# A change to a kernel

A Trainium2 kernel in raw Bass. Each change is traced through the code before it is run; then its result is given, and at the end why.

## The inputs

From the reference program:

~~~python
D_MODEL = 1024
BATCH = 1
SEQ = 256
DEPTH = 1
D_MIX = D_MODEL
ATTN_HEAD_DIM = 64
ATTN_HEADS = (D_MIX // 2) // ATTN_HEAD_DIM
ATTN_KV_HEADS = 2
ATTN_WIDTH = ATTN_HEADS * ATTN_HEAD_DIM
ATTN_KV_WIDTH = ATTN_KV_HEADS * ATTN_HEAD_DIM
WINDOW = 128
BLOCK = 128
ROPE_THETA = 10000.0
GLA_HEADS = 4
GLA_WIDTH = D_MIX - ATTN_WIDTH
GLA_DV = GLA_WIDTH // GLA_HEADS
GLA_DK = GLA_DV // 2
GLA_QK_WIDTH = GLA_HEADS * GLA_DK
GLA_GATE_RANK = 16
GLA_GATE_TAU = 16.0
GLA_CHUNK = 64
D_FF = 2816
PLE_DIM = 256
EPS = 1e-6
IN_SIZES = (ATTN_WIDTH, ATTN_KV_WIDTH, ATTN_KV_WIDTH,
            GLA_QK_WIDTH, GLA_QK_WIDTH, GLA_WIDTH, GLA_GATE_RANK, GLA_WIDTH)
D_IN = sum(IN_SIZES)
DEPTH_2 = 2
N_AB_LAYERS = (DEPTH_2 + 1) // 2
N_C_LAYERS = DEPTH_2 // 2
M_HEADS = 4
M_QK_DIM = 64
M_V_DIM = 128
M_CHUNK = 64
GATE_SOFTCAP = 15.0
G_HEADS = 4
G_K_DIM = 128
G_V_DIM = 128
G_CHUNK = 64
SHORT_CONV = 4
C_HEADS = 8
C_K_DIM = D_MODEL // C_HEADS
C_V_DIM = D_MODEL // C_HEADS
C_CHUNK = 32
def setup_inputs(seed=0):
    out = dict(first_inputs(seed))
    for name, value in second_inputs(seed + 1).items():
        if name != "x":
            out[name + "_2"] = value
    return out
def setup_inputs(seed=0):
    import zlib
    import numpy as np
    out = dict(_drawn_inputs(seed))
    spreads = {}
    factors = {'q_norm': 6.104,
     'k_norm': 5.215,
     'attn_sinks': 31.34,
     'ple_gate_norm': 3.801,
     'ffn_conv_b_2': 2.739}
    for name, (base, spread) in spreads.items():
        noise = np.random.default_rng([zlib.crc32(name.encode()), seed]).standard_normal(out[name].shape)
        drawn = base * np.exp(spread * noise) if base else spread * noise
        out[name] = __import__('jax').numpy.asarray(drawn.astype(out[name].dtype))
    for name, factor in factors.items():
        out[name] = (out[name] * factor).astype(out[name].dtype)
    return out
~~~

## The kernel

This version passes the check below. Parts that the changes do not touch are left out, as marked.

~~~python
from contextlib import ExitStack
import numpy as np
import concourse.bass as bass
from concourse import mybir
F32 = mybir.dt.float32
F32R = mybir.dt.float32r
U32 = mybir.dt.uint32
ALU = mybir.AluOpType
ACT = mybir.ActivationFunctionType
AX_X = mybir.AxisListType.X
P = 128
SEQ = 256
NT = SEQ // P
D = 1024
# ... lines 15 to 25 left out
PARTS = [("ffn0", 3 * GROUPS), ("mix0", 10), ("mix0o", 4), ("ffn1", 3 * GROUPS), ("emb", 1), ("ple", 4),
         ("ab", 15), ("abo", 4), ("ffn2", 3 * GROUPS), ("hg", 16), ("hgo", 4), ("ffn3", 3 * GROUPS)]
# ... lines 28 to 49 left out
class Steps:
# ... lines 51 to 57 left out
    def did(self, engine, name):
        assert name not in self.made, name
        self.count[engine] = self.count.get(engine, 0) + 1
        self.made[name] = (f"{engine}_done", self.count[engine])
        return self.sem(f"{engine}_done"), 1
    def after(self, name):
        if self.numbered is None:
            return self.sem("pe_done"), 1
        s, n = self.numbered[name]
        return self.sem(s), n
def build(nc, A, out, numbered, stop=None):
    const_at, _ = shape_constants()
    ctx = ExitStack()
    with ctx:
        steps = Steps(nc, ctx, numbered)
        after = steps.after
# ... lines 74 to 82 left out
        hidh = sb("hidh", [P, 2, 2, SEQ], F32R)
# ... lines 84 to 88 left out
        zero_r = sb("zero_r", [P, P], F32R)
        arena = sb("arena", [P, 13824])
        psum = ctx.enter_context(nc.psum_tensor("psum", [P, 8, BANK], F32))
# ... lines 92 to 100 left out
        def bank(b, a=0, n=BANK):
            return psum[:, b, a:a + n]
# ... lines 103 to 129 left out
        GAINS = [("ffn0", [A["ffn1_norm"][0]], "ffn0.n11"), ("mix0", [A["mix_norm"][0]], "mix0.n11"),
                 ("ffn1", [A["ffn2_norm"][0]], "ffn1.n11"), ("emb", [A["ple_norm"][0]], "emb.e1"),
                 ("ple", [A["ple_gate_norm"][0]], "ple.n11"),
                 ("ab", [ng[0, 0]], "ab.n11"), ("abh", [A["ab_m_norm_2"][0], A["ab_g_norm_2"][0]], "ab.last"),
                 ("abp", [ng[0, 1]], "abo.p11"),
                 ("ffn2", [ng[0, 2]], "ffn2.n11"), ("ffn2p", [ng[0, 3]], "ffn2.p11"),
                 ("hg", [ng[1, 0]], "hg.n11"), ("hgh", [A["c_norm_2"][0]], "hg.last"), ("hgp", [ng[1, 1]], "hgo.p11"),
                 ("ffn3", [ng[1, 2]], "ffn3.n11"), ("ffn3p", [ng[1, 3]], "ffn3.p11")]
# ... lines 138 to 141 left out
        def pool_gain(pool, name):
            n, _ = gain_at[name]
# ... lines 144 to 160 left out
        FFN = SWIGLU + CONVFF
# ... lines 162 to 173 left out
        def sp_gate_up(sp, s, i, n, g):
            wg, wu, _ = FFN[n]
# ... lines 176 to 204 left out
        def split_hi(act, p, shape=(4, 512), i=0):
# ... lines 206 to 209 left out
            r, hi, _ = piece_of(p, shape)
            nc.scalar.activation(hi, r, ACT.Copy).then_inc(hi_done, 1)
        def split_lo(dve, p, shape=(4, 512), i=0):
# ... lines 213 to 218 left out
        def three(pe_out, sh, sl, mh, ml, start, stop):
            nc.tensor.matmul(pe_out, sh, mh, start=start, stop=False, skip_group_check=True)
            nc.tensor.matmul(pe_out, sh, ml, start=False, stop=False, skip_group_check=True)
            return nc.tensor.matmul(pe_out, sl, mh, start=False, stop=stop, skip_group_check=True)
        def pe_turn(pe, X, t, b, to, tile, ready):
            pe.wait_ge(*after(ready))
            for c in range(4):
                last = nc.tensor.transpose(bank(to, c * P, P), tile[:, t, b * BANK + c * P:b * BANK + c * P + P], ident)
# ... lines 227 to 230 left out
        def act_turn(act, X, t, b, at):
            src, hi, _ = turned(t, b, at)
# ... lines 233 to 249 left out
        ADD = {"ffn0": 0.5, "mix0o": 1.0, "ffn1": 0.5}
        POST = {"abo": "abp", "ffn2": "ffn2p", "hgo": "hgp", "ffn3": "ffn3p"}
        TILE_FIRST = ("mix0", "ple", "ab")
# ... lines 253 to 257 left out
        def turn_bank(X, t, b):
            return (4 if X == "hg" else 0) + 2 * t + b
# ... lines 260 to 272 left out
        def act_between(act, prev, X):
# ... lines 274 to 277 left out
            def gate(t, b):
                act.wait_ge(*product_ready(prev, t, b))
                nc.scalar.activation(cut(sgm, t, b), bank(2 * t + b), ACT.Sigmoid).then_inc(*steps.did("act", f"ple.g{t}{b}"))
# ... lines 281 to 285 left out
            if prev != "ple":
# ... lines 287 to 304 left out
            elif X in TILE_FIRST:
                if prev == "ple":
# ... lines 307 to 310 left out
                if prev != "ple":
                    act_rstd(act, X, "ss", 0)
                if prev == "ple":
                    gate(1, 0)
                first_pieces(split_hi, act, X, (2,))
                if prev != "ple":
                    squares(1, 0)
                turn(0, 0)
                if prev == "ple":
                    gate(1, 1)
                if X == "ple":
                    act.wait_ge(used, 2 * first_slot["ple"])
                turn(0, 1)
                if prev == "ple":
                    squares(1, 0)
                first_pieces(split_hi, act, X, (3,))
                squares(1, 1)
                if prev != "ple":
# ... lines 329 to 362 left out
        def pool_between(pool, prev, X):
            if prev != "ple":
# ... lines 365 to 369 left out
                nc.gpsimd.tensor_scalar(m, total[:, 2 * t:2 * t + 1], EPS, None, ALU.add).then_inc(*steps.did("pool", f"{X}.ssm{t}"))
                pool.wait_ge(*after(f"{X}.ss{t}1"))
                pool.wait_ge(*after(f"{X}.ssm{t}"))
                nc.gpsimd.tensor_tensor(m, m, total[:, 2 * t + 1:2 * t + 2], ALU.add).then_inc(*steps.did("pool", f"{X}.ssn{t}"))
                pool.wait_ge(*after(f"{X}.ssn{t}"))
                nc.gpsimd.tensor_tensor(m, m, half_power[:, 0:1], ALU.pow).then_inc(*steps.did("pool", f"{X}.ssr{t}"))
        def dve_between(dve, prev, X):
            post = prev in POST
            def product_gain(t, b):
                g = gain_of(dve, POST[prev])
                dve.wait_ge(*after(f"{prev}.ps{t}{b}"))
                nc.vector.tensor_tensor(cut(nrm, t, b), bank(2 * t + b), g[:, b * BANK:b * BANK + BANK], ALU.mult)\
                    .then_inc(*steps.did("dve", f"{prev}.p{t}{b}"))
            def gated(t, b):
                dve.wait_ge(*after(f"ple.g{t}{b}"))
                nc.vector.tensor_tensor(cut(sgm, t, b), cut(sgm, t, b), cut(emb, t, b), ALU.mult).then_inc(*steps.did("dve", f"ple.m{t}{b}"))
            def add(t, b):
                hh = cut(h, t, b)
                if prev in ADD:
                    dve.wait_ge(*product_ready(prev, t, b))
                    last = nc.vector.scalar_tensor_tensor(hh, bank(2 * t + b), ADD[prev], hh, ALU.mult, ALU.add)
                elif post:
                    dve.wait_ge(*after(f"{prev}.psr{t}"))
                    dve.wait_ge(*after(f"{prev}.p{t}{b}"))
                    last = nc.vector.scalar_tensor_tensor(hh, cut(nrm, t, b), row_sums(prev)[1][:, t:t + 1], hh, ALU.mult, ALU.add)
                else:
                    gated(t, b)
                    dve.wait_ge(*after(f"ple.m{t}{b}"))
                    last = nc.vector.tensor_tensor(hh, hh, cut(sgm, t, b), ALU.add)
                last.then_inc(*steps.did("dve", f"{prev}.h{t}{b}"))
            def normed(t, b):
                g = gain_of(dve, X)
                dve.wait_ge(*after(f"{X}.ssr{t}"))
                nc.vector.scalar_tensor_tensor(cut(nrm, t, b), cut(h, t, b), row_sums(X)[1][:, t:t + 1],
                                               g[:, b * BANK:b * BANK + BANK], ALU.mult, ALU.mult)\
                    .then_inc(*steps.did("dve", f"{X}.n{t}{b}"))
            def turn(t, b):
                dve_turn(dve, X, t, b, turn_bank(X, t, b))
            if post:
                product_gain(0, 0)
                product_gain(0, 1)
                add(0, 0)
                add(0, 1)
                if X:
                    normed(0, 0)
                    normed(0, 1)
                product_gain(1, 0)
                add(1, 0)
                product_gain(1, 1)
                add(1, 1)
                if X:
                    turn(0, 0)
            elif X in TILE_FIRST:
                add(0, 0)
                add(0, 1)
                normed(0, 0)
                normed(0, 1)
                add(1, 0)
                first_pieces(split_lo, dve, X, (2,))
# ... lines 429 to 437 stand in the diff
                return
            elif prev == "x":
                normed(0, 0)
                normed(0, 1)
                normed(1, 0)
                normed(1, 1)
                for t, b in BANKS:
                    turn(t, b)
                return
            else:
                add(0, 0)
                add(0, 1)
                normed(0, 0)
                normed(0, 1)
                add(1, 0)
                add(1, 1)
                turn(0, 0)
            if X:
                normed(1, 0)
                normed(1, 1)
                turn(1, 0)
                turn(0, 1)
                turn(1, 1)
        EARLY_TURN = {"ffn0": 2, "mix0o": 2, "ffn1": 2, "ple": 3}
        def pe_turn_first(pe, X):
            for b in range(2):
                pe_turn(pe, X, 0, b, turn_bank(X, 0, b), nrm, f"{X}.n0{b}")
# ... lines 465 to 490 stand in the diff
                    if k % 2 == 0:
                        wait_turned(pe, X, k // 2)
                    piece(1, k)
        def wait_turned(pe, X, b):
            pe.wait_ge(*after(f"{X}.xl1{b}"))
        def pe_piece(pe, p, hi, lo, start, i=0, tile=None):
            pe.wait_ge(lo_done, p + 1 + 2 * RING * i)
            wh, wl = weights(p, 1, D)
            for t, b in BANKS:
                if tile in (None, t):
                    tok, col = slice(t * P, t * P + P), slice(b * BANK, b * BANK + BANK)
                    last = three(bank(2 * t + b), hi[:, tok], lo[:, tok], wh[:, 0, col], wl[:, 0, col], start=start, stop=False)
            if tile != 0:
                last.then_inc(used, 1)
        def pe_last_pieces(pe, X, p, parts, split=(), ready={}):
            following = dict(steps_of).get(X)
            early = EARLY_TURN.get(X) if following else None
            rest = [n for n in range(len(parts)) if n not in split]
            order = [(0, b, n) for b in range(2) for n in split]
            order += [(0, b, n) for b in range(2) for n in rest]
            order += [(1, b, n) for b in range(2) for n in range(len(parts))]
            waited = set()
            for t, b, n in order:
                if n not in waited:
                    waited.add(n)
                    if n in ready:
                        pe.wait_ge(*ready[n])
                    pe.wait_ge(lo_done, p + n + 1)
                if (t, b, n) == (1, 1, early):
                    pe_turn_first(pe, following)
                hi, lo = parts[n]
                tok, col = slice(t * P, t * P + P), slice(b * BANK, b * BANK + BANK)
                wh, wl = weights(p + n, 1, D)
                last = three(bank(2 * t + b), hi[:, tok], lo[:, tok], wh[:, 0, col], wl[:, 0, col],
                             start=False, stop=(n == len(parts) - 1))
                if (t, b) == (1, 1):
                    last.then_inc(used, 1)
                elif n == len(parts) - 1:
                    last.then_inc(*steps.did("pe", f"{X}.acc{t}{b}"))
        def pe_out(pe, part, k, tile=None):
            if k == 0 and tile is None:
                wait_turned(pe, part, 0)
            pe_piece(pe, 2 * first_slot[part] + k, xh[:, k, :], xl[:, k, :], k == 0, tile=tile)
        def pe_out_last(pe, part):
            wait_turned(pe, part, 1)
            first = 4
            for k in range(4, first):
                pe_out(pe, part, k)
            pe_last_pieces(pe, part, 2 * first_slot[part] + first, [(xh[:, k, :], xl[:, k, :]) for k in range(first, 8)])
        def pe_unit(pe, p, rows=(), columns=(), shape=(4, 512), which=(0, 1, 2, 3), tile=None):
            for k in which:
                pe.wait_ge(lo_done, p + k + 1)
                wh, wl = weights(p + k, shape[0] // 2, shape[1])
                for kk in range(2):
                    kc = 2 * k + kk
                    for c0, c1, outs, starts in rows:
                        for t in range(NT) if tile is None else (tile,):
                            tok = slice(t * P, t * P + P)
                            last = three(outs[t], xh[:, kc, tok], xl[:, kc, tok], wh[:, kk, c0:c1], wl[:, kk, c0:c1],
# ... lines 550 to 579 left out
        def pe_down(pe, n, g, q, p, i):
            pe.wait_ge(hid_lo, g + n * GROUPS + 1)
            for c in range(2):
                pe_piece(pe, p + c, hidh[:, q, c, :], hidl[:, q, c, :], False, i)
        def pe_ffn(pe, n):
# ... lines 585 to 588 left out
            for b in range(4):
                nc.tensor.matmul(bank(b), zero_r[:, :], xh[:, 0:2, :], start=True, stop=True, skip_group_check=True)
# ... lines 591 to 603 left out
            pe_last_pieces(pe, X, b + 10, [(hidh[:, q, c, :], hidl[:, q, c, :]) for q in (1, 0) for c in range(2)],
# ... lines 605 to 607 left out
        def act_hidden(act, n, g, q, p, i):
            G0 = n * GROUPS
            first = isinstance(g, int) and g == 0
            act.wait_ge(used, p + 2 * RING * i - (0 if first else 2))
# ... lines 612 to 645 left out
        def act_hid_hi(act, n, g, q, p, i):
# ... lines 647 to 649 left out
            nc.scalar.activation(hidh[:, q], hp[:, q], ACT.Copy).then_inc(hid_hi, 1)
        def dve_hid_lo(dve, n, g, q):
            dve.wait_ge(hid_hi, g + n * GROUPS + 1)
            nc.vector.tensor_tensor(hidl[:, q], hp[:, q], hidh[:, q].bitcast(F32), ALU.subtract).then_inc(hid_lo, 1)
        def act_ffn(act, n, following):
# ... lines 655 to 681 left out
            first_pieces(split_hi, act, following, (0, 1))
            if n == 1:
                act_turn_p(act)
        def dve_ffn(dve, n, following):
# ... lines 686 to 712 left out
            first_pieces(split_lo, dve, following, (0, 1))
# ... lines 714 to 717 left out
        def more_pieces(split, eng, st):
            if st in ("ple", "ab"):
                first_pieces(split, eng, st, (4, 5))
        def first_pieces(split, eng, st, which):
            for k in which if st in stages else ():
                if st in ("ple", "ab"):
                    first, shape = (2 * first_slot["emb"], (2, D)) if st == "ple" else (2 * first_slot["ab"], (8, 16))
                    split(eng, first + k, shape if k < 2 else (4, 512) if st == "ab" else (2, D))
                else:
                    split(eng, 2 * first_slot[st] + k)
# ... lines 728 to 742 left out
        PROJ = {
            "mix0": [unit(w_in, (AQ, AK)), unit(w_in, (AK, GK)), unit(w_in, (GK, GV), (GR, GO)),
# ... lines 745 to 747 left out
            "ple": wide(w_ple),
            "abo": wide(A["ab_w_out_2"][0]),
            "hgo": wide(A["c_w_out_2"][0]),
            "ab": [[((8, 16), [((ALL, ALL, slice(8 * m, 8 * m + 8)), ab_in.rearrange("(k p) n -> p k n", p=P)[:, :, a:a + 8])
# ... lines 752 to 754 left out
            "hg": [unit(c_in, (n, n + 512)) for n in (1024, 0, 1536, 512, 2048, 3072, 3584, 2560)],
# ... lines 756 to 775 left out
        def pe_a_proj(pe):
            X = "mix0"
# ... lines 778 to 785 left out
        def act_a_rows(act):
            act.wait_ge(used, piece_at("mix0", 2))
# ... lines 788 to 963 left out
        def act_g_q(act):
            act.wait_ge(used, piece_at("mix0", 2))
            nc.scalar.activation(gq, bank(4), ACT.Copy, scale=0.125).then_inc(*steps.did("act", "g.q"))
        def dve_g_k(dve):
            dve.wait_ge(used, piece_at("mix0", 3))
            nc.vector.tensor_copy(gk, bank(5)).then_inc(*steps.did("dve", "g.k"))
            nc.vector.tensor_copy(glrT, psum[0:16, 6, 0:256]).then_inc(*steps.did("dve", "g.rT"))
        def pe_g_v(pe, which):
            pe.wait_ge(*after("a.kn"))
            pe_unit(pe, piece_at("mix0", 3), rows=[(0, 512, [bank(3), bank(7)], (True, True))], which=which)
        def act_g_v(act):
            act.wait_ge(used, piece_at("mix0", 4))
# ... lines 976 to 978 left out
        def pe_g_gate(pe, which):
            pe.wait_ge(*after("g.v1"))
            pe_unit(pe, piece_at("mix0", 4), rows=[(0, 512, [bank(3), bank(7)], (True, True))], which=which)
        def pe_g_alpha(pe):
            pe.wait_ge(*after("g.rT"))
            for c in range(2):
                last = nc.tensor.matmul(bank(6, c * 256, 256), gate_up[:, c * P:c * P + P], glrT, start=(c == 0), stop=True,
                                        skip_group_check=True)
# ... lines 987 to 1006 left out
                part = slice(c * 256, c * 256 + 256)
                nc.vector.tensor_tensor_scan(gb[:, part], ones.broadcast_to([P, 256]), la[:, part], 0.0, ALU.mult, ALU.add)\
                    .then_inc(*steps.did("dve", f"g.cum{c}"))
            dve.wait_ge(*after("g.cum1"))
            nc.vector.tensor_scalar(gb, gb, 1.0 / 16.0, None, ALU.mult).then_inc(*steps.did("dve", "g.b"))
        def dve_level_x(dve, X, n, half, b, e, ready):
            blocks = lambda a: a.rearrange("p (m r) -> p m r", r=2 * half)
            left, right = slice(0, half), slice(half, 2 * half)
            for name in ready:
                dve.wait_ge(*after(name))
            ref = blocks(b)[:, :, half - 1:half].broadcast_to([P, b.shape[1] // (2 * half), half])
            nc.vector.tensor_tensor(blocks(e)[:, :, right], blocks(b)[:, :, right], ref, ALU.subtract)\
                .then_inc(*steps.did("dve", f"{X}.x{n}r"))
            nc.vector.tensor_tensor(blocks(e)[:, :, left], ref, blocks(b)[:, :, left], ALU.subtract)\
                .then_inc(*steps.did("dve", f"{X}.x{n}"))
        def dve_level_l(dve, X, n, half, q, k, e, l, ready=()):
            blocks = lambda a: a.rearrange("p (m r) -> p m r", r=2 * half)
            left, right = slice(0, half), slice(half, 2 * half)
            for name in ready:
                dve.wait_ge(*after(name))
            dve.wait_ge(*after(f"{X}.e{n}"))
            nc.vector.tensor_tensor(blocks(l)[:, :, right], blocks(q)[:, :, right], blocks(e)[:, :, right], ALU.mult)\
                .then_inc(*steps.did("dve", f"{X}.l{n}r"))
            nc.vector.tensor_tensor(blocks(l)[:, :, left], blocks(k)[:, :, left], blocks(e)[:, :, left], ALU.mult)\
                .then_inc(*steps.did("dve", f"{X}.l{n}"))
        def act_level(act, X, n, e):
            act.wait_ge(*after(f"{X}.x{n}"))
            nc.scalar.activation(e, e, ACT.Exp).then_inc(*steps.did("act", f"{X}.e{n}"))
        ALL_LEVELS = [P] + LEVELS
        BANKS2 = ((4, 5), (6, 7))
        G_ORDER = [8, 0, 1, 2, 3, 4, 5, 6, 7]
        def pe_g_step(pe, s):
            n = G_ORDER[s]
            for name in (("a.pT11", "a.pT20"), ("a.pT21", "g.sil1"))[s] if s < 2 else (f"g.put{G_ORDER[s - 2]}",):
                pe.wait_ge(*after(name))
            if n < len(ALL_LEVELS):
                pe.wait_ge(*after(f"g.l{n}"))
                l = r = g_l[n % 2]
            else:
                l, r = gk, gq
            for c in range(2):
                if n == 0:
                    for par in range(2):
                        part = slice(64 * par, 64 * par + 64)
                        last = nc.tensor.matmul(bank(BANKS2[s % 2][par], c * P, P), l[part, c * 256:c * 256 + P],
                                                r[part, c * 256 + P:c * 256 + 256], start=True, stop=True)
                    continue
                for t in range(NT):
                    tok = slice(c * 256 + t * P, c * 256 + t * P + P)
                    for par in range(2):
                        part = slice(64 * par, 64 * par + 64)
                        last = nc.tensor.matmul(bank(BANKS2[s % 2][par], (2 * c + t) * P, P), l[part, tok], r[part, tok],
                                                start=True, stop=True)
            last.then_inc(*steps.did("pe", f"g.P{n}"))
        def pe_g_levels(pe):
            for s in range(1, len(G_ORDER)):
                pe_g_step(pe, s)
                if s == 2:
                    for t in range(NT):
# ... lines 1066 to 1071 stand in the diff
            dve.wait_ge(*after(f"g.P{n}"))
            if n == 0:
                nc.vector.tensor_copy(g_cross, psum[:, b:b + 2, 0:256]).then_inc(*steps.did("dve", "g.put0"))
                return
            dve.wait_ge(*after({8: "g.at0", 1: "g.put8"}.get(n, f"g.put{n - 1}")))
            eight = lambda a: a.rearrange("p (k n) -> p k n", k=8)
            at, new = g_at.rearrange("p q n -> p (q n)"), psum[:, b:b + 2, :].rearrange("p q n -> p (q n)")
            if n == 8:
                mask = ident.bitcast(U32).unsqueeze(1).broadcast_to([P, 8, P])
                nc.vector.copy_predicated(eight(at), mask, eight(new)).then_inc(*steps.did("dve", "g.put8"))
                return
            half = ALL_LEVELS[n]
            right = lambda a: a.rearrange("p (k m r) -> p k m r", k=8, r=2 * half)[:, :, :, half:]
            mask = cst(f"level{half}").rearrange("p (m r) -> p m r", r=2 * half)[:, :, half:]
            mask = mask.bitcast(U32).unsqueeze(1).broadcast_to([P, 8, P // (2 * half), half])
            nc.vector.copy_predicated(right(at), mask, right(new)).then_inc(*steps.did("dve", f"g.put{n}"))
        def dve_g_exponents(dve, n):
            dve_level_x(dve, "g", n, ALL_LEVELS[n], gb, g_e[n % 2], [f"g.l{n - 2}"] if n >= 2 else ["g.b"])
        def dve_g_decayed(dve, n):
            ready = [f"g.P{n - 2}"] if n >= 2 else ["a.eT21"] if n == 1 else ["g.q"]
            dve_level_l(dve, "g", n, ALL_LEVELS[n], gq, gk, g_e[n % 2], g_l[n % 2], ready)
        def dve_g_levels(dve):
            levels = len(ALL_LEVELS)
            for n in range(2, levels):
                dve_g_put(dve, n - 1)
                dve_g_decayed(dve, n)
                if n + 2 < levels:
                    dve_g_exponents(dve, n + 2)
                if n in (3, 4):
                    dve_turn(dve, "mix0o", n - 3, 0, n - 3)
                if n in (5, 6):
                    out_splits(split_lo, dve, "mix0o", (n - 5,))
            for s in (levels - 1, levels):
                dve_g_put(dve, s)
        def act_g_levels(act):
            for n in range(2, len(ALL_LEVELS)):
                act_level(act, "g", n, g_e[n % 2])
                if n == 3:
                    for t in range(NT):
                        act_turn(act, "mix0o", t, 0, t)
                if n >= 3:
                    out_splits(split_hi, act, "mix0o", (n - 3,) if n < 7 else ())
        def act_g_gate(act):
            act.wait_ge(used, piece_at("mix0o", 0))
            act.wait_ge(*after("a.eT21"))
            for t, b in ((0, 3), (1, 7)):
                nc.scalar.activation(sil[:, t, :], bank(b), ACT.Silu).then_inc(*steps.did("act", f"g.sil{t}"))
            log_exp_table()
        def pe_g_out(pe):
            pe.wait_ge(*after(f"g.put{len(ALL_LEVELS) - 1}"))
            pe.wait_ge(*after("g.v1"))
            for t in range(NT):
                for hd in range(4):
                    par, c = hd % 2, hd // 2
                    o = bank(4 + t, hd * P, P)
                    last = nc.tensor.matmul(o, g_at[:, par, (2 * c + t) * P:(2 * c + t) * P + P], gv[:, t, hd * P:hd * P + P],
                                            start=True, stop=(t == 0))
                    if t == 1:
                        last = nc.tensor.matmul(o, g_cross[:, par, c * P:c * P + P], gv[:, 0, hd * P:hd * P + P],
# ... lines 1131 to 1150 left out
        def sp_mix0(sp):
            sp_proj(sp, "mix0")
# ... lines 1153 to 1182 left out
        def act_mix0(act):
            M = lambda u: piece_at("mix0", u)
# ... lines 1185 to 1213 left out
            first_pieces(split_hi, act, "ffn1", (0, 1))
        def dve_mix0(dve):
            M = lambda u: piece_at("mix0", u)
# ... lines 1217 to 1249 left out
            first_pieces(split_lo, dve, "ffn1", (0, 1))
# ... lines 1251 to 1255 left out
        def act_turn_p(act):
            act.wait_ge(*after("emb.T"))
            act.wait_ge(used, tail_at(2 * first_slot["ffn1"]) + 8)
# ... lines 1259 to 1263 left out
        def pe_ple(pe):
# ... lines 1265 to 1274 left out
            pe_between(pe, "ple", lambda t, k: pe_out(pe, "ple", k, tile=t))
            pe_out_last(pe, "ple")
        def made(t):
            return psum[:, 4 + 2 * t:6 + 2 * t, :]
        def act_ple(act):
            total = emb_sums[0]
            act.wait_ge(used, 2 * first_slot["ple"])
# ... lines 1282 to 1284 left out
            out_splits(split_hi, act, "ple", range(4, 8))
            act.wait_ge(*after("emb.ss1"))
            first_pieces(split_hi, act, "ab", (0, 1))
# ... lines 1288 to 1293 left out
        def dve_ple(dve):
            _, r = emb_sums
# ... lines 1296 to 1300 left out
            out_splits(split_lo, dve, "ple", (4, 5, 6, 7))
            first_pieces(split_lo, dve, "ab", (0, 1))
        ab_p = {"small": 2 * first_slot["ab"]}
# ... lines 1304 to 1316 left out
        m_den, m_ss, m_r, k_ss, k_r, q_ss, q_r, d_ss, d_r = (few.take(8) for _ in range(9))
        exa, glast, kdecay, eg1, beg = (few.take(4) for _ in range(5))
# ... lines 1319 to 1355 left out
        def pe_ab_first(pe):
            def piece(t, k):
                if k == (0 if t else 2):
                    if t == 1:
                        wait_turned(pe, "ab", 1)
                    for m in range(2):
                        pe.wait_ge(lo_done, ab_p["small"] + m + 1)
                        wh, wl = weights(ab_p["small"] + m, 4, 16)
                        for kk in range(4):
                            kc = 4 * m + kk
                            tok = slice(t * P, t * P + P)
                            last = three(bank(7, t * 16, 16), xh[:, kc, tok], xl[:, kc, tok], wh[:, kk, :], wl[:, kk, :],
                                         start=(kc == 0 and t == 0), stop=(kc == KC - 1))
                        if t == 1:
                            last.then_inc(used, 1)
                pe_unit(pe, ab_p["mv"], rows=[(0, 512, [bank(0), bank(1)], (True, True))], which=(k,), tile=t)
            pe_between(pe, "ab", piece)
# ... lines 1373 to 1409 left out
        def pe_gate_sums(pe):
# ... lines 1411 to 1414 left out
            nc.tensor.matmul(bank(7, 0, 8), upper, l[:, 0, :], start=True, stop=True, skip_group_check=True)
            nc.tensor.matmul(bank(7, 8, 4), ones_sq, l[:, 0, 0:4], start=False, stop=False, skip_group_check=True)
            nc.tensor.matmul(bank(7, 8, 4), upper, l[:, 1, 0:4], start=False, stop=True, skip_group_check=True)
            nc.tensor.matmul(bank(7, 12, 4), upper, l[:, 1, 4:8], start=False, stop=True, skip_group_check=True)\
                .then_inc(*steps.did("pe", "gate.cum"))
            for x in range(4):
                lf = [l[:, t, x:x + 1].broadcast_to([P, P]) for t in range(NT)]
                o = lambda t: bank(4 + x // 2, (x % 2) * 256 + t * P, P)
                nc.tensor.matmul(o(0), lf[0], upper, start=(x % 2 == 0), stop=True, skip_group_check=True)
                nc.tensor.matmul(o(1), lf[0], ones_sq, start=False, stop=False, skip_group_check=True)
                last = nc.tensor.matmul(o(1), lf[1], upper, start=False, stop=True, skip_group_check=True)
            last.then_inc(*steps.did("pe", "gate.rowm"))
            pe.wait_ge(*after("gate.col"))
            for t in range(NT):
                for x in range(4):
                    last = nc.tensor.matmul(bank(6 + t, x * P, P), l[:, t, 4 + x:5 + x].broadcast_to([P, P]), upper,
                                            start=(x == 0), stop=True, skip_group_check=True)
# ... lines 1432 to 1549 left out
        def pool_delta(pool):
# ... lines 1551 to 1557 left out
            for name, a, at, done in (("m.sig", arena[:, 9216:10240], 0, "m.sigg"), ("d.gate", gtmp, 512, "ab.last")):
# ... lines 1559 to 1604 left out
            pe.wait_ge(*after("dXT"))
            for t in range(NT):
                for x in range(4):
                    last = nc.tensor.transpose(bank(4 + t, x * P, P), tok_head(dXT)(t, x), ident)
            last.then_inc(*steps.did("pe", "dX.T"))
        def act_delta_start(act):
            for name, dst, b in (("dN", dN, 0), ("dX", dX, 4)):
                act.wait_ge(*after(f"{name}.T"))
                nc.scalar.activation(by_t(dst), psum[:, b:b + 2, :], ACT.Copy).then_inc(*steps.did("act", name))
        def solved(n, t):
            return f"dX.{n}{t}"
        def pe_delta_level(pe, n, part):
            for t in range(NT):
                if part == 0:
                    for name in ("dN", "dX") if n == 0 else (f"dXTn{n - 1}{t}",):
                        pe.wait_ge(*after(name))
                    for x in range(4):
                        last = nc.tensor.matmul(bank(t, x * P, P), tok_head(dN)(t, x), tok_head(dXT)(t, x), start=True, stop=True)
                    last.then_inc(*steps.did("pe", f"dV.p{n}{t}"))
                    continue
                pe.wait_ge(*after(f"dV{n}{t}"))
                if n > 0:
                    pe.wait_ge(*after(f"dXn{n - 1}{t}"))
                for x in range(4):
                    last = nc.tensor.matmul(bank(2 + t, x * P, P), tok_head(dX)(t, x), tok_head(dV)(t, x), start=True, stop=True)
                last.then_inc(*steps.did("pe", f"dXT.p{n}{t}"))
                if n < len(SOLVE) - 1:
                    for x in range(4):
                        last = nc.tensor.matmul(bank(4 + t, x * P, P), tok_head(dV)(t, x), tok_head(dX)(t, x), start=True, stop=True)
                    last.then_inc(*steps.did("pe", f"dX.p{n}{t}"))
        def dve_delta_level(dve, n):
            four = lambda a: a.rearrange("p (k n) -> p k n", k=4)
            mask = cst(f"level{SOLVE[n]}").unsqueeze(1).broadcast_to([P, 4, P])
            half = lambda a, t: a[:, t * 512:t * 512 + 512]
            for t in range(NT):
                dve.wait_ge(*after(f"dV.p{n}{t}"))
                nc.vector.tensor_tensor(four(half(dV, t)), four(bank(t)), mask, ALU.mult).then_inc(*steps.did("dve", f"dV{n}{t}"))
            for t in range(NT):
                dve.wait_ge(*after(f"dXT.p{n}{t}"))
                if n > 0:
                    dve.wait_ge(*after(f"dXTn{n - 1}{t}"))
                nc.vector.tensor_tensor(half(dXT, t), half(dXT, t), bank(2 + t), ALU.subtract).then_inc(*steps.did("dve", f"dXTn{n}{t}"))
                if n < len(SOLVE) - 1:
                    dve.wait_ge(*after(f"dX.p{n}{t}"))
                    nc.vector.tensor_tensor(half(dX, t), half(dX, t), bank(4 + t), ALU.subtract).then_inc(*steps.did("dve", f"dXn{n}{t}"))
        def four_heads(pe, b, lhs, rhs, name):
            for x in range(4):
                last = nc.tensor.matmul(bank(b, x * P, P), lhs(x), rhs(x), start=True, stop=True)
            last.then_inc(*steps.did("pe", name))
        head = lambda a: lambda x: a[:, x * P:x * P + P]
        def pe_delta_out(pe):
            n = len(SOLVE) - 1
            pe.wait_ge(*after(f"dXTn{n}0"))
            four_heads(pe, 0, head(dXT[:, 0:512]), head(vb[:, 0:512]), "d.u0p")
            pe.wait_ge(*after("d.u0"))
            pe.wait_ge(*after("d.kdec"))
            four_heads(pe, 1, head(krow[:, 0:512]), head(u0), "d.Sp")
            four_heads(pe, 5, head(dat[:, 0:512]), head(u0), "d.o0p")
            pe.wait_ge(*after("d.S"))
# ... lines 1664 to 1671 stand in the diff
            four = lambda a: a.rearrange("p (k n) -> p k n", k=4)
            dve.wait_ge(*after("kdecay"))
            dve.wait_ge(*after("kT2.T"))
            nc.vector.tensor_tensor(four(krow[:, 0:512]), four(krow[:, 0:512]), kdecay.unsqueeze(2).broadcast_to([P, 4, P]), ALU.mult)\
                .then_inc(*steps.did("dve", "d.kdec"))
            dve.wait_ge(*after("eg1"))
            nc.vector.tensor_tensor(beg, eg1, gbeta[:, 4:8], ALU.mult).then_inc(*steps.did("dve", "beg"))
        def dve_delta_out(dve):
            four = lambda a: a.rearrange("p (k n) -> p k n", k=4)
            wide = lambda a: a.unsqueeze(2).broadcast_to([P, 4, P])
            dve.wait_ge(*after("d.u0p"))
            nc.vector.tensor_copy(u0, bank(0)).then_inc(*steps.did("dve", "d.u0"))
            dve.wait_ge(*after("d.Sp"))
            nc.vector.tensor_copy(dS, bank(1)).then_inc(*steps.did("dve", "d.S"))
            for t in range(NT):
                dve_turn(dve, "abo", t, 0, 6 + t)
            out_splits(split_lo, dve, "abo", (2,))
            dve.wait_ge(*after("d.kSp"))
            dve.wait_ge(*after("beg"))
            nc.vector.tensor_tensor(four(u1), four(bank(2)), wide(beg), ALU.mult).then_inc(*steps.did("dve", "d.ks"))
            dve.wait_ge(*after("d.ks"))
            nc.vector.tensor_tensor(u1, vb[:, 512:1024], u1, ALU.subtract).then_inc(*steps.did("dve", "d.rhs"))
            m = mix[:, 1, 512:1024]
            dve.wait_ge(*after("d.qSp"))
            nc.vector.tensor_tensor(four(m), four(bank(3)), wide(eg1), ALU.mult).then_inc(*steps.did("dve", "d.qs"))
            dve.wait_ge(*after("d.u1p"))
            nc.vector.tensor_copy(u1, bank(0)).then_inc(*steps.did("dve", "d.u1"))
            nc.vector.tensor_copy(mix[:, 0, 512:1024], bank(5)).then_inc(*steps.did("dve", "d.o0"))
            dve.wait_ge(*after("d.o1p"))
            dve.wait_ge(*after("d.qs"))
            nc.vector.tensor_tensor(m, m, bank(4), ALU.add).then_inc(*steps.did("dve", "d.o1"))
            out_splits(split_lo, dve, "abo", (3,))
            dve.wait_ge(*after("d.osq"))
            nc.vector.tensor_reduce(d_ss, d_sq.rearrange("p (k d) -> p k d", d=P), AX_X, ALU.add).then_inc(*steps.did("dve", "d.ss"))
            out_splits(split_lo, dve, "abo", (4,))
            dve.wait_ge(*after("d.r"))
            m4 = mix[:, :, 512:1024].rearrange("p t (k d) -> p t k d", k=4)
            nc.vector.tensor_tensor(m4, m4, spread_heads(d_r), ALU.mult).then_inc(*steps.did("dve", "d.n"))
            dve.wait_ge(*after("d.n"))
            dve.wait_ge(*after("ab.last"))
            for t in range(NT):
                nc.vector.tensor_tensor(mix[:, t, 512:1024], mix[:, t, 512:1024], gtmp[:, t * 512:t * 512 + 512], ALU.mult)\
                    .then_inc(*steps.did("dve", f"abo.n{t}"))
        def pe_ab(pe):
            pe_ab_first(pe)
            pe_gate_sums(pe)
            pe_conv_unit(pe, "dk", ["mvE"])
            pe_m_scores(pe)
            pe_conv_unit(pe, "dq", ["dx", "glast"])
            pe_m_out(pe)
            pe_conv_unit(pe, "dv", ["dk.c0"])
            pe_rows(pe, "dk", ["dk.y", "m.h"])
            pe_rows(pe, "dq", ["dq.y"])
            pe.wait_ge(*after("dq.c0"))
            pe_unit(pe, ab_p["mo"], rows=[(0, 512, [bank(6), bank(7)], (True, True))])
            pe_rows(pe, "dv", ["dv.y"])
            pe_cols(pe, "kT2.T", krow, 4, ["krow"])
            pe_cols(pe, "kbT.T", kb, 6, ["kb", "m.sig"])
            pe_cols(pe, "qT2.T", qrow, 2, ["qrow"])
            dg_piece = lambda k: pe_unit(pe, ab_p["dg"], rows=[(0, 512, [bank(6), bank(7)], (True, True))], which=(k,))
# ... lines 1732 to 1735 left out
            for n in range(len(SOLVE)):
# ... lines 1737 to 1742 left out
                if n == 3:
                    for t in range(NT):
                        pe_turn(pe, "abo", t, 0, 6 + t, mix, "d.gate")
            pe_delta_out(pe)
            pe_turn_after(pe)
        def pe_turn_after(pe):
            for k in range(4):
                if k == 0:
                    pe.wait_ge(*after("d.u1"))
                if k == 3:
                    for t in range(NT):
                        pe_turn(pe, "abo", t, 1, 6 + t, mix, f"abo.n{t}")
                pe_out(pe, "abo", k)
            pe_out_last(pe, "abo")
        def act_ab(act):
# ... lines 1758 to 1796 left out
            out_splits(split_hi, act, "abo", (0, 1))
# ... lines 1798 to 1800 left out
            for t in range(NT):
                act_turn(act, "abo", t, 0, 6 + t)
            out_splits(split_hi, act, "abo", (2, 3, 4, 5))
# ... lines 1804 to 1806 left out
            for t in range(NT):
                act_turn(act, "abo", t, 1, 6 + t)
            out_splits(split_hi, act, "abo", (6, 7))
            first_pieces(split_hi, act, "ffn2", (0, 1))
        def dve_ab(dve):
# ... lines 1812 to 1857 left out
            for n in range(len(SOLVE)):
                dve_delta_level(dve, n)
                if n in (2, 3):
                    out_splits(split_lo, dve, "abo", (n - 2,))
            dve_delta_out(dve)
            out_splits(split_lo, dve, "abo", (5,))
            for t in range(NT):
                dve_turn(dve, "abo", t, 1, 6 + t)
            out_splits(split_lo, dve, "abo", (6, 7))
            first_pieces(split_lo, dve, "ffn2", (0, 1))
# ... lines 1868 to 1880 left out
        lb_d, lb, rest = (few.take(8) for _ in range(3))
        h_ss, h_r = (few.take(8), few.take(8)), (few.take(8), few.take(8))
        wide2 = lambda b: psum[:, b:b + 2, :].rearrange("p b n -> p (b n)")
        hu = lambda n: piece_at("hg", n)
# ... lines 1885 to 1889 left out
        LEAD = 2
        AFTER = [1, 1, 1, 2, 1, 2, 1, 1, 2, 1, 1, 1, 2, 1, 2, 2, 0, 0]
        H_STEPS = [(u, n) for u in range(2) for n in LEVEL_ORDER]
        def pieces_after(g):
            first = LEAD + sum(AFTER[:g])
            return [hu(2) + first + k for k in range(AFTER[g])] if g < len(AFTER) else []
# ... lines 1896 to 1936 left out
        def act_h_v(act, u):
            act.wait_ge(used, hu(HV[u]) + 4)
            act.wait_ge(*after("hg.T11"))
# ... lines 1940 to 1982 left out
        def dve_h_put(dve, g):
# ... lines 1984 to 1992 left out
            before = {8: f"{X}.at0", 1: f"{X}.put8"}.get(n, f"{X}.put{n - 1}")
# ... lines 1994 to 2040 left out
        def dve_h_out_gain(dve, u):
# ... lines 2042 to 2044 left out
            nc.vector.tensor_tensor(mix[:, :, 512 * u:512 * u + 512], psum[:, b:b + 2, :],
                                    g[:, 512 * u:512 * u + 512].unsqueeze(1).broadcast_to([P, NT, 512]), ALU.mult)\
                .then_inc(*steps.did("dve", "hg.last" if u else "ho0.g"))
        def dve_h_out_gate(dve, u, t):
            dve.wait_ge(*after("hg.last" if u else "ho0.g"))
# ... lines 2050 to 2056 left out
        def pe_hg(pe):
            pe_between(pe, "hg")
            for p in range(hu(0), hu(2) + LEAD):
                if p in (hu(0), hu(0) + 2):
                    wait_turned(pe, "hg", (p - hu(0)) // 2)
# ... lines 2062 to 2082 left out
        def act_hg(act):
# ... lines 2084 to 2125 left out
            first_pieces(split_hi, act, "ffn3", (0, 1))
        def dve_hg(dve):
# ... lines 2128 to 2175 left out
            first_pieces(split_lo, dve, "ffn3", (0, 1))
# ... lines 2177 to 2235 left out
        STAGES = ["ffn0", "mix0", "ffn1", "ple", "ab", "ffn2", "hg", "ffn3"]
        stages = STAGES[:STAGES.index(stop) + 1] if stop else STAGES
        ENDS = dict(zip(STAGES, ["ffn0", "mix0o", "ffn1", "ple", "abo", "ffn2", "hgo", "ffn3"]))
        steps_of = list(zip(["x"] + [ENDS[st] for st in stages], stages + [None]))
        LATE = {"x": (0, 1, 2, 3), "mix0o": (2, 3), "abo": (2, 3), "ffn2": (2, 3), "hgo": (2, 3)}
# ... lines 2241 to 2243 left out
        def _(sp):
            sp.dma_start(h[:, 0, :], A["x"][0, 0:P, :]).then_inc(x_in[0], 16)
            for st in stages:
                if st.startswith("ffn"):
                    sp_ffn(sp, int(st[3]))
                elif st == "mix0":
                    sp_mix0(sp)
                else:
                    for part in {"ple": ("emb", "ple"), "ab": ("ab", "abo"), "hg": ("hg", "hgo")}[st]:
# ... lines 2253 to 2260 left out
        def _(pool):
# ... lines 2262 to 2265 left out
            for prev, st in steps_of:
# ... lines 2267 to 2271 left out
                elif st in ("mix0", "ffn1", "ffn3"):
                    next_gain(pool, gains)
                elif st in ("ffn2", "hg"):
                    next_gain(pool, gains)
                    next_gain(pool, gains)
                if st == "mix0":
                    pool_mix0(pool)
                if st == "ple":
# ... lines 2280 to 2282 left out
                if st == "ab":
                    pool_ab(pool, gains)
                if st == "hg":
                    pool_hg(pool, gains)
        @block.scalar
        def _(act):
            act_loads(act)
            act.wait_ge(*after("eps_col"))
            for prev, st in steps_of:
                act_between(act, prev, st)
                first_pieces(split_hi, act, st, LATE.get(prev, ()))
                if st and st.startswith("ffn"):
                    act_ffn(act, int(st[3]), following[st])
                if st == "mix0":
                    act_mix0(act)
                if st == "ple":
                    act_ple(act)
                if st == "ab":
                    act_ab(act)
                if st == "hg":
                    act_hg(act)
        @block.vector
        def _(dve):
            nc.vector.memset(zero_r[:, :].bitcast(F32), 0.0).then_inc(*steps.did("dve", "zero_r"))
            nc.vector.memset(ones, 1.0).then_inc(*steps.did("dve", "ones"))
            nc.vector.memset(eps_col, EPS).then_inc(*steps.did("dve", "eps_col"))
            for prev, st in steps_of:
                dve_between(dve, prev, st)
                first_pieces(split_lo, dve, st, LATE.get(prev, ()))
                if st and st.startswith("ffn"):
                    dve_ffn(dve, int(st[3]), following[st])
                if st == "mix0":
                    dve_mix0(dve)
                if st == "ple":
                    dve_ple(dve)
                if st == "ab":
                    dve_ab(dve)
                if st == "hg":
                    dve_hg(dve)
        @block.tensor
        def _(pe):
            pe.wait_ge(ident_in, 16)
            pe.wait_ge(*after("ones"))
            for st in stages:
                if st.startswith("ffn"):
                    pe_ffn(pe, int(st[3]))
                if st == "mix0":
                    pe_mix0(pe)
                if st == "ple":
                    pe_ple(pe)
                if st == "ab":
                    pe_ab(pe)
                if st == "hg":
                    pe_hg(pe)
        return steps.made
def kernel(**inputs):
# ... lines 2339 to 2350 left out
    _, numbering = program(None)
    nc, _ = program(numbering)
    r = _run(nc, [arrays], core_ids=[0])
    return r.results[0]["out_0"]
~~~

## The check

Each version is built for the chip and then run in the instruction-level simulator with its race detector on. The run must end, and the outputs must be finite and agree with the reference within bounds. A version can fail by a data race, a semaphore race, a deadlock, NaN or inf, wrong values, a read of memory that it has not written, or a refusal by the build. The simulator fills memory that was never written with NaN and refuses most reads of bytes that still belong to an earlier tile.

## Change 1, to the kernel above

~~~diff
--- before.py
+++ after.py
@@ -429,9 +429,12 @@
                 turn(0, 0)
                 add(1, 1)
                 turn(0, 1)
+                if X != "mix0":
+                    first_pieces(split_lo, dve, X, (3,))
                 normed(1, 0)
                 normed(1, 1)
-                first_pieces(split_lo, dve, X, (3,))
+                if X == "mix0":
+                    first_pieces(split_lo, dve, X, (3,))
                 more_pieces(split_lo, dve, X)
                 turn(1, 0)
                 turn(1, 1)
@@ -465,26 +468,41 @@
         def pe_turn_second(pe, X):
             for b in range(2):
                 pe_turn(pe, X, 1, b, turn_bank(X, 1, b), nrm, f"{X}.n1{b}")
+        IDLE_TURN = {"ffn1": 13, "ffn2": 20, "hg": 20, "ffn3": 20}
+        IDLE_TURNED = {"ffn1": 3, "ffn2": 2, "hg": 2, "ffn3": 2}
+        IDLE_BANK = {"hg": (6, 2)}
+        def pe_idle_products(pe, n, to):
+            for _ in range(n):
+                nc.tensor.matmul(bank(to), zero_r[:, :], hidh[:, 0, :, :], start=True, stop=True, skip_group_check=True)
         def pe_between(pe, X, piece=None):
             prev = dict((st, p) for p, st in steps_of)[X]
             if prev not in EARLY_TURN:
                 pe_turn_first(pe, X)
             if X == "ple":
+                pe.wait_ge(*after("ple.xl01"))
+                piece(0, 0)
+                piece(0, 1)
                 pe_turn_second(pe, X)
-                pe.wait_ge(*after("ple.xl01"))
-                for k in range(4):
-                    piece(0, k)
+                piece(0, 2)
+                piece(0, 3)
                 wait_turned(pe, X, 1)
                 for k in range(4):
                     piece(1, k)
                 return
             if piece:
+                if X == "ab":
+                    pe_idle_products(pe, 6, 4)
                 pe.wait_ge(*after(f"{X}.xl00"))
                 piece(0, 0)
+                if X == "ab":
+                    pe_idle_products(pe, 6, 4)
                 piece(0, 1)
                 pe.wait_ge(*after(f"{X}.xl01"))
                 piece(0, 2)
+            first, second = IDLE_BANK.get(X, (4, 4))
+            pe_idle_products(pe, IDLE_TURN.get(X, 0), first)
             pe_turn_second(pe, X)
+            pe_idle_products(pe, IDLE_TURNED.get(X, 0), second)
             if piece:
                 piece(0, 3)
                 for k in range(4):
@@ -1066,6 +1084,8 @@
                         pe_turn(pe, "mix0o", t, 0, t, mix, "a.mix1")
                 if s in (6, 7):
                     pe_out(pe, "mix0o", s - 6)
+                elif s in (2, 3, 4, 5):
+                    pe_idle_products(pe, 4, 7)
         def dve_g_put(dve, s):
             n = G_ORDER[s]
             b = BANKS2[s % 2][0]
@@ -1664,8 +1684,11 @@
             pe.wait_ge(*after(f"dXTn{n}1"))
             four_heads(pe, 2, lambda x: head_tok(kT2)(1, x), head(dS), "d.kSp")
             four_heads(pe, 3, lambda x: head_tok(qT2)(1, x), head(dS), "d.qSp")
+            wait_turned(pe, "abo", 0)
+            pe_idle_products(pe, 6, 6)
             pe.wait_ge(*after("d.rhs"))
             four_heads(pe, 0, head(dXT[:, 512:1024]), head(u1), "d.u1p")
+            pe_idle_products(pe, 2, 6)
             pe.wait_ge(*after("d.u1"))
             four_heads(pe, 4, head(dat[:, 512:1024]), head(u1), "d.o1p")
         def dve_delta_prep(dve):
~~~

### Trace

1. The diff, hunk by hunk.
   - `dve_between`, tile-first branch: for `ple` and `ab`, `split_lo` of piece 3 moves ahead of `normed(1, 0)` and `normed(1, 1)`. It touches `lo_done`.
   - `pe_idle_products`: matmuls of `zero_r` by `hidh[:, 0, :, :]` over a full bank, with no increment.
   - `pe_between`: `ple` runs pieces 0 and 1 before the second turn. `ab` gets 6 + 6 idle products on bank 4. `ffn1`, `ffn2` and `ffn3` get idle products on bank 4, and `hg` gets them on banks 6 and 2.
   - `pe_g_levels`: four idle products on bank 7 at s = 2, 3, 4, 5.
   - `pe_delta_out`: a wait on `abo` turned, 6 idle products on bank 6, and 2 more after `d.u1p`.

2. Does moving `split_lo` 3 close a cycle? ACT issues `first_pieces(split_hi, act, X, (3,))` after `turn(0, 1)` and, for `ab`, after `squares(1, 0)`. Those need the first-tile turns and `ple.h10`. DVE has issued `add(1, 0)`, `add(1, 1)` and both tile-0 turns before the moved split. `squares(1, 1)` already followed that `split_hi` on ACT, so `ssr1` and `normed(1, *)` depended on it before. The move adds no backward edge.

3. Can PE in `ple` run `piece(0, 0)` and `piece(0, 1)` before the second turn? `pe_out` waits for `lo_done` at k = 0 and k = 1. These are `first_pieces` entries 2 and 3, since `first` is taken from `emb`. DVE now issues both before `normed(1, *)`. The pieces write banks 0 and 1, whose transposes have been consumed once `ple.xl01` is reached. The second turn uses banks 2 and 3. Pieces k = 2 and 3 come from `more_pieces`, which DVE issues after `normed(1, 1)`, and PE has issued the second turn by then. The order is sound as far as the printed lines show.

4. Are the idle operands legal and written? `zero_r` is [128, 128] F32R. `hidh[:, 0, :, :]` is 2 × 256 = 512 F32R columns, and the output is 512 fp32, exactly one bank. `pe.wait_ge(*after("ones"))` covers `zero_r`, which an earlier counted DVE instruction writes. The first idle use is in `mix0`, after `ffn0` has filled `hidh[:, 0]` and PE has read it for the down products. The next writer, `act_hid_hi`, follows `act_hidden`, whose `act.wait_ge(used, ...)` needs PE work issued after the idles. Matmuls complete in program order, as the Trainium skill's TensorE page says, so the operand is safe.

5. `pe_between`, bank by bank.
   - `ffn1`, bank 4: the GLA output was there. The finished `mix0o` products depended on turning the result normed from it.
   - `ffn2`, bank 4: `d.o1` read it before `abo.n1`, which the final `abo` turn needs.
   - `hg`, bank 6: the gate/up values there feed the hidden values that the last down products waited for. The bank 2 idles come after `pe_turn_second`, which waits for `hg.n10` and `hg.n11`. Those follow `add(1, 0)`, which follows `product_gain(1, 0)`, which itself waits for `ffn2.ps10`. Both bank 2 readers are finished.
   - `ffn3`, bank 4: the gate and turn chain of `hgo` precedes it. Part of `hg` is left out, so its exact banks cannot be listed.
   - `ab`, bank 4: `made(0)` covers banks 4 and 5. In `dve_ple`, `r` can be used only in the omitted lines ahead of `out_splits(split_lo, dve, "ple", (4, 5, 6, 7))`, and PE waits for those splits' `lo_done` before it finishes `ple`. Some lines of `act_ple` are left out, so an ACT reader there cannot be excluded in full.

6. `pe_g_levels`, with real numbers. `BANKS2 = ((4, 5), (6, 7))` and `G_ORDER = [8, 0, 1, 2, 3, ...]`. Step s writes `BANKS2[s % 2][par]`.
   - s = 1: n = 0, so banks 6 and 7 get columns 0 to 255, and PE increments for `g.P0`.
   - s = 2: n = 1, so banks 4 and 5 are written. The step waits for `g.put8` and `g.l1`.
   - s = 3: n = 2, so banks 6 and 7 are written. The step waits for `g.put0`.
   - s = 5: n = 4, so banks 6 and 7 are written again, after `g.put2`.

   The new line is `elif s in (2, 3, 4, 5): pe_idle_products(pe, 4, 7)`. Is bank 7 free at any of these points?

7. Take s = 3. `last.then_inc(*steps.did("pe", f"g.P{n}"))` publishes `g.P2` with bank 7 filled for par = 1: four 128-column blocks, the whole bank. PE then issues four `start=True` zero products on `bank(7)` with no wait between. On DVE, `dve_g_put(dve, 3)` sets `b = BANKS2[1][0] = 6`, waits for `g.P2`, and reads `psum[:, 6:8, :]` in `copy_predicated`. The increment for `g.P2` precedes the idle products, so DVE may read bank 7 while PE writes it. The wait on `g.put2` is in `pe_g_step(pe, 5)`, two steps too late. Nothing orders the pair.

8. Could the timing or the values rescue it? The idle products bring zeros into the odd-head scores of level 2. DVE still has to wait for `g.put0` and `g.put1` before `g.put2`, so the zeros may well land first and the scores would be lost. The data is live: `g_at[:, par, ...]` feeds `pe_g_out`. The PSUM page also makes a TensorE write concurrent with a VectorE read of one bank and quadrant a collision.

9. Even trips: at s = 2, bank 7 still holds the n = 0 product. PE has waited only for `g.put8`, while `tensor_copy(g_cross, psum[:, b:b + 2, 0:256])` with b = 6 may be pending. The `pe_turn` calls at s = 2 wait for `a.mix1`, which printed lines do not tie to `g.put0`. At s = 4, PE has waited for `g.put1` only, so `g.put2` may still be reading bank 7. At s = 5 the fault of step 7 recurs with `g.P4`.

10. `pe_delta_out`: the bank 6 idles follow `wait_turned(pe, "abo", 0)`, so `abo.xl10` has been reached. DVE issues turns t = 0 and t = 1 after `d.S`, before `d.ks` and `d.rhs`, and both hang only on ACT's turns and the transposes PE issued at n = 3. No cycle appears. Bank 6 held the t = 0 transpose, consumed before `xl10`. Its next use is the b = 1 turn, on PE itself. This place closes.

11. Weighing: the turn reorderings and the bank 4, 6 and 2 idles hold on the printed lines. The bank 7 idles in the GLA level loop overwrite score products that DVE has been told to read, with no edge from `g.put2` or `g.put4` back to them. The missing edge is present on every schedule, and `mix0` is the second stage. The race detector is expected to report a PE write against a DVE read of PSUM bank 7. Wrong values would follow behind it.

Verdict before the run: it fails with a data race (chance of passing: 3 in 100).

### Result

The version failed with a data race.

~~~text
PsumBankConflict: PSUM bank conflict (core 0): PE WRITE(psum) and the earlier DVE READ(psum) both use PSUM bank 7, partitions 0-31, and nothing orders them: the earlier instruction is DVE instruction #200 and engine PE is only synchronized with DVE instructions through #199.
Prior Instruction I-3176 : DVE TensorCopy wait:S[pe_done]>=24 out=[dt.float32@arena_set+8320:[[13824, 128], [1, 512]]] in=[dt.float32@psum_set+3072:[[4096, 128], [512, 2], [1, 256]]]  update:S[dve_done]++1
Current Instruction I-6519 :  PE Matmult out=[dt.float32@psum_set+3584:[[4096, 128], [1, 512]]] in=[dt.float32r@hidh_set:[[1024, 128], [1, 512]], dt.float32r@zero_r_set:[[128, 128], [1, 128]]] start_tensor_calc=True stop_tensor_calc=True tile_size=(128, 128) tile_position=(0, 0) 
  Fil
~~~

## Trying a fix

Step 9 found this at `s = 2`: prior DVE #200 is `g.put0`'s copy of banks 6 and 7, while PE is synchronized through #199, `g.put8`. A repair must put each idle group into the pair that `pe_g_step`'s own wait has just freed, before the scores; steps 3 to 5 are mended likewise.

~~~diff
--- before.py
+++ after.py
@@ -1058,4 +1058,6 @@
             for name in (("a.pT11", "a.pT20"), ("a.pT21", "g.sil1"))[s] if s < 2 else (f"g.put{G_ORDER[s - 2]}",):
                 pe.wait_ge(*after(name))
+            if s in (2, 3, 4, 5):
+                pe_idle_products(pe, 4, BANKS2[s % 2][1])
             if n < len(ALL_LEVELS):
                 pe.wait_ge(*after(f"g.l{n}"))
@@ -1085,6 +1087,4 @@
                 if s in (6, 7):
                     pe_out(pe, "mix0o", s - 6)
-                elif s in (2, 3, 4, 5):
-                    pe_idle_products(pe, 4, 7)
         def dve_g_put(dve, s):
             n = G_ORDER[s]
~~~

The idles for steps 2 to 5 now write bank 5 or 7 after the wait for that pair's last put. The same step's scores then overwrite all 512 columns with `start=True`, so no zero reaches a reader. No wait or increment is added, so numbering and progress stand. The remaining risk is a later fault that this one hid, likeliest at the bank 4 idles of `ab` or the bank 6 idles of `hg`, whose earlier readers are partly left out. Chance of passing: 82 in 100.

The patched version passed the check.

The run confirms that the race is gone and that no second fault shows; it was not run on a chip. The patch cures the fault and keeps all sixteen filler matmuls. It gives up their place after the scores: they now stand ahead of each step's scores. No run tested the other hunks alone. "#199, `g.put8`" guesses at left-out lines: `a.mix1`, also waited for at s = 2, in the `pe_turn` calls, holds that number. "A repair must" says too much: a wait for the last reader of bank 7 ahead of each idle group would also order the pair.

## Why change 1 failed

The deciding rule, that two engines on one bank and quadrant must be ordered, comes from the PSUM page of the Trainium skill and the message. The page makes such an overlap a hardware error on a chip. Before the change, s = 2 wrote its level products to banks 4 and 5 and transposes to banks 0 and 1, and s = 3 returned to banks 6 and 7 only after its wait for `g.put0`.

The trace in hindsight. Steps 6 to 9 decided it. The pair that the run reported stands in step 9, while the trace led with `g.put2` at s = 3, a real but later instance.
Step 8 is false in one detail: when the idle products of s = 3 are issued, `g.put0` is already done, because `pe_g_step(pe, 3)` waited for it, so only `g.put1` can still be pending ahead of `g.put2`.
Step 11 is false in one phrase. "The missing edge is present on every schedule" should say that the edge is absent on every schedule.
Parts of steps 3, 4 and 5 rested on left-out lines, among them the bank 4 readers in `act_ple` and the banks of `hg`. The patched version keeps those edits and passed the check, so the checker found no fault there. That settles nothing about a chip.

To carry over. When filler matmuls without waits are added to a loop that alternates PSUM bank pairs, check at every trip which reader of the chosen bank PE has already waited for. A bank that belongs to the other trip's pair may still be unread, and so may a bank of the trip's own pair once its products are issued.
